# A change to a kernel

A Trainium2 kernel in Tile. Each change is traced through the code before it is run; then its result is given, and at the end why.

## The inputs

From the reference program:

~~~python
D_MODEL = 1024
BATCH = 1
SEQ = 1024
DEPTH = 2
DEC_BATCH = 1
DEC_SEQ = 64
PAST_LEN = 128
CHUNK = 64
N_A = DEPTH // 2
N_B = DEPTH - N_A
RMS_EPS = 1e-5
RW_HEAD = 64
RW_HEADS = D_MODEL // RW_HEAD
D_DECAY_LORA = 64
D_AAA_LORA = 64
D_GATE_LORA = 160
LNX_EPS = 64e-5
HEAD_DIM = 64
N_Q_HEADS = D_MODEL // HEAD_DIM
N_KV_HEADS = 4
GROUP = N_Q_HEADS // N_KV_HEADS
WINDOW = 128
WIN_CHUNKS = WINDOW // CHUNK
ROT_DIM = HEAD_DIM // 4
ROPE_THETA = 500000.0
ATTN_SCALE = 1.0 / math.sqrt(HEAD_DIM)
NEG_INF = -1e30
D_FF = ((8 * D_MODEL // 3 + 255) // 256) * 256
kernel_name = "yoco_rwkv7_swa_sink_stream_step"
_drawn_inputs = setup_inputs
def setup_inputs(seed: int = 0) -> dict:
    key = jax.random.key(seed)
    ks = iter(jax.random.split(key, 48))
    nrm = lambda shape, scale: jax.random.normal(next(ks), shape, jnp.float32) * scale
    gain = lambda shape: 1.0 + nrm(shape, 0.02)
    D = D_MODEL
    KVW = N_KV_HEADS * HEAD_DIM
    QW = N_Q_HEADS * HEAD_DIM
    return {
        "x_prompt": nrm((BATCH, SEQ, D), 1.0),
        "x_sample": nrm((DEC_BATCH, DEC_SEQ, D), 1.0),
        "state_wkv": nrm((N_A, DEC_BATCH, RW_HEADS, RW_HEAD, RW_HEAD), 0.5),
        "state_shift": nrm((N_A, DEC_BATCH, D), 1.0),
        "cache_k": nrm((DEC_BATCH, WINDOW, N_KV_HEADS, HEAD_DIM), 1.0),
        "cache_v": nrm((DEC_BATCH, WINDOW, N_KV_HEADS, HEAD_DIM), 1.0),
        "norm_mix": gain((DEPTH, D)),
        "norm_ffn": gain((DEPTH, D)),
        "rw_mu": jax.random.uniform(next(ks), (N_A, 6, D), jnp.float32),
        "rw_w_rkv": nrm((N_A, 3, D, D), D ** -0.5),
        "rw_w0": -1.5 + nrm((N_A, D), 1.0),
        "rw_w1": nrm((N_A, D, D_DECAY_LORA), D ** -0.5),
        "rw_w2": nrm((N_A, D_DECAY_LORA, D), 0.1 * D_DECAY_LORA ** -0.5),
        "rw_a0": nrm((N_A, D), 0.1),
        "rw_a1": nrm((N_A, D, D_AAA_LORA), D ** -0.5),
        "rw_a2": nrm((N_A, D_AAA_LORA, D), 0.5 * D_AAA_LORA ** -0.5),
        "rw_g1": nrm((N_A, D, D_GATE_LORA), D ** -0.5),
        "rw_g2": nrm((N_A, D_GATE_LORA, D), D_GATE_LORA ** -0.5),
        "rw_k_k": 0.85 + nrm((N_A, D), 0.02),
        "rw_k_a": gain((N_A, D)),
        "rw_r_k": nrm((N_A, RW_HEADS, RW_HEAD), 0.1),
        "rw_lnx_w": gain((N_A, D)),
        "rw_lnx_b": nrm((N_A, D), 0.02),
        "rw_w_o": nrm((N_A, D, D), D ** -0.5),
        "kv_norm": gain((D,)),
        "w_kv": nrm((D, 2 * KVW), D ** -0.5),
        "b_kv": nrm((2 * KVW,), 0.02),
        "w_q": nrm((N_B, D, QW), D ** -0.5),
        "b_q": nrm((N_B, QW), 0.02),
        "attn_sinks": nrm((N_B, N_KV_HEADS, GROUP), 1.0),
        "w_o": nrm((N_B, QW, D), QW ** -0.5),
        "b_o": nrm((N_B, D), 0.02),
        "ffn_w_in": nrm((DEPTH, D, 2 * D_FF), D ** -0.5),
        "ffn_w_out": nrm((DEPTH, D_FF, D), D_FF ** -0.5),
        "norm_final": gain((D,)),
    }
def setup_inputs(seed=0):
    import zlib
    import numpy as np
    out = dict(_drawn_inputs(seed))
    spreads = {}
    factors = {'norm_ffn': 2.966,
     'rw_w1': 6.173,
     'rw_w2': 5.738,
     'rw_k_k': 30.844,
     'rw_lnx_w': 4.653,
     'rw_lnx_b': 4.156,
     'kv_norm': 8.184,
     'b_kv': 8.128,
     'b_q': 8.0,
     'attn_sinks': 64.0,
     'b_o': 16.154,
     'norm_final': 23.221}
    for name, (base, spread) in spreads.items():
        noise = np.random.default_rng([zlib.crc32(name.encode()), seed]).standard_normal(out[name].shape)
        drawn = base * np.exp(spread * noise) if base else spread * noise
        out[name] = __import__('jax').numpy.asarray(drawn.astype(out[name].dtype))
    for name, factor in factors.items():
        out[name] = (out[name] * factor).astype(out[name].dtype)
    return out
~~~

## The kernel

This version passes the check below. Parts that the changes do not touch are left out, as marked.

~~~python
import math
from collections import deque, namedtuple
from contextlib import ExitStack
import concourse.bass as bass
import concourse.tile as tile
from concourse import mybir
from concourse._compat import with_exitstack
F32 = mybir.dt.float32
F32R = mybir.dt.float32r
AF = mybir.ActivationFunctionType
ALU = mybir.AluOpType
AX = mybir.AxisListType
PSUM = bass.MemoryType.PSUM
DRAM = bass.MemoryType.DRAM
EM05 = math.exp(-0.5)
LNX_EPS = 64e-5
def bc(ap, n):
    return ap.unsqueeze(len(ap.shape)).broadcast_to(list(ap.shape) + [n])
def mid(ap, n):
    return ap.unsqueeze(1).broadcast_to([ap.shape[0], n] + list(ap.shape[1:]))
class Two:
    def __init__(self, tc):
        self.tc, self.pe = tc, 0
    def at(self, pe, rest):
        self.pe, self.tc.cur_priority = int(pe * 1000000), int(rest * 1000000)
    def __enter__(self):
        self.rest, self.tc.cur_priority = self.tc.cur_priority, self.pe
    def __exit__(self, *a):
        self.pe, self.tc.cur_priority = self.tc.cur_priority, self.rest
        return False
class Rwkv:
    def __init__(self, tc, sb, ps, cst, scr):
        self.tc, self.nc, self.sb, self.ps, self.c, self.scr = tc, tc.nc, sb, ps, cst, scr
        self.n = 0
        self.two = Two(tc)
    def t(self, shape, tag, bufs=1, dt=F32):
        self.n += 1
        return self.sb.tile(shape, dt, name=f"r_{tag}_{self.n}", tag=tag, bufs=bufs)
    def p(self, shape, tag, bufs):
        self.n += 1
        return self.ps.tile(shape, F32, name=f"p_{tag}_{self.n}", tag=tag, bufs=bufs)
    def pp(self):
        return self.p([128, 512], "rp", 2)
    def pc(self):
        return self.p([128, 512], "rc", 2)
    def mm(self, *a, **k):
        with self.two:
            self.nc.tensor.matmul(*a, **k)
    def tr(self, *a):
        with self.two:
            self.nc.tensor.transpose(*a)
    def tmp(self, n=64):
        return self.t([128, 8, 65], "rt", 3)[:, :, :n]
    def start(self):
        nc = self.nc
        self.W = self.sb.tile([128, 8, 64], F32, name="W", tag="W", bufs=1)
        nc.gpsimd.memset(self.W, 0.0)
    def prep(self, ch):
        nc, c = self.nc, self.c
        V, S, G = nc.vector, nc.scalar, nc.gpsimd
        r = self.t([128, 8, 64], "r_r")
        k = self.t([128, 8, 64], "r_k")
        a = self.t([128, 8, 64], "r_a")
        s = self.t([128, 8, 64], "r_s", 2)
        flat = lambda x: x.rearrange("p a b -> p (a b)")
        for x, n in ((s, "s"), (k, "k"), (a, "a"), (r, "r")):
            nc.sync.dma_start(flat(x), self.scr[n][ch])
        kkr, sq = self.tmp(), self.tmp()
        G.tensor_tensor(out=kkr, in0=k, in1=bc(c["k_k"], 64), op=ALU.mult)
        S.activation(sq, kkr, AF.Square)
        pn = self.pp()[0:64, 0:16].rearrange("p (par j) -> p par j", par=2)
        for j in range(8):
            self.mm(pn[:, :, j], lhsT=sq[:, j, :], rhs=c["bd"][:, 0:128:64], start=True, stop=True)
        n4 = self.t([128, 32], "n4")
        for q in range(4):
# ... lines 76 to 81 left out
        IP, P = s, self.tmp(65)
# ... lines 83 to 85 left out
        S.activation(IP, s, AF.Exp, scale=-1.0)
        PC = self.t([128, 8], "PC", 3)
        V.tensor_copy(PC, P[:, :, 63])
        AR = self.t([128, 8, 2, 64], "AR", 3)
        BK = self.t([128, 8, 2, 64], "BK")
        V.tensor_tensor(out=AR[:, :, 1, :], in0=r, in1=P, op=ALU.mult)
        kp = self.t([128, 8, 64], "rkr")
        V.scalar_tensor_tensor(out=kp, in0=a, scalar=-1.0, in1=bc(c["k_a"], 64), op0=ALU.add, op1=ALU.mult)
        V.scalar_tensor_tensor(out=kp, in0=kp, scalar=1.0, in1=k, op0=ALU.add, op1=ALU.mult)
        V.tensor_tensor(out=BK[:, :, 1, :], in0=kp, in1=IP, op=ALU.mult)
        V.tensor_tensor(out=a, in0=a, in1=kkr, op=ALU.mult)
        V.tensor_tensor(out=BK[:, :, 0, :], in0=a, in1=IP, op=ALU.mult)
        V.scalar_tensor_tensor(out=AR[:, :, 0, :], in0=kkr, scalar=-1.0, in1=Pex, op0=ALU.mult, op1=ALU.mult)
        G.tensor_tensor(out=kp, in0=kp, in1=r, op=ALU.mult)
        G.tensor_tensor(out=kp, in0=kp, in1=bc(c["r_k"], 64), op=ALU.mult)
        X = self.t([128, 16, 128], "G", 2)
        flat2 = lambda x: x.rearrange("p a b -> p (a b)")
        for g in range(2):
            ps = [self.pp().rearrange("p (a b) -> p a b", a=4) for _ in range(2)]
            for i in range(4):
                for par in range(2):
                    h = slice(64 * par, 64 * par + 64)
                    self.mm(ps[par][:, i, :], lhsT=flat2(BK[h, 4 * g + i]), rhs=flat2(AR[h, 4 * g + i]), start=True, stop=True)
            for par in range(2):
                V.tensor_tensor(out=X[:, 8 * par + 4 * g:8 * par + 4 * g + 4, :], in0=ps[par], in1=mid(c["mask"], 4), op=ALU.mult)
        vf = self.t([128, 8, 64], "vf", 3)
        nc.sync.dma_start(flat(vf), self.scr["v"][ch])
        pb = self.pp()
        self.mm(pb, lhsT=c["bd"], rhs=flat(kp), start=True, stop=True)
        V.tensor_tensor(out=flat(vf), in0=pb, in1=flat(vf), op=ALU.mult)
        return dict(AR=AR, BK=BK, X=X, PC=PC, vf=vf, nl=nl)
    def prep2(self, d):
        nc = self.nc
        V, S = nc.vector, nc.scalar
        AR, X = d["AR"], d["X"]
        d["W"] = self.inverse(X, d["nl"])
        Xh = X.rearrange("p (par j) t -> p j par t", par=2)
        V.tensor_copy(Xh[0:64, :, 0, 0:64], AR[0:64, :, 0, :])
        S.copy(Xh[0:64, :, 1, 0:64], AR[64:128, :, 0, :])
        flat2 = lambda x: x.rearrange("p a b -> p (a b)")
        BT = d["BT"] = self.t([128, 16, 64], "BT")
        ps = [self.pp().rearrange("p (a b) -> p a b", a=8) for _ in range(2)]
        for i in range(8):
            for par in range(2):
                h = slice(64 * par, 64 * par + 64)
                self.tr(ps[par][:, i, :], flat2(d["BK"][h, i]), self.c["id"][h, h])
        for par in range(2):
            S.copy(BT[:, 8 * par:8 * par + 8, :], ps[par])
    def inverse(self, X, nl):
        nc, c = self.nc, self.c
        V, S, G = nc.vector, nc.scalar, nc.gpsimd
        W = self.W
        Xh = X.rearrange("p (par j) t -> p j par t", par=2)
        st = self.t([128, 1024], "f4", 2)
        for q in range(4):
            d = 32 * (q % 2)
            src = Xh[d:d + 32, :, q // 2, d:d + 32].rearrange("p j t -> p t j").unsqueeze(2).broadcast_to([32, 32, 4, 8])
            S.copy(st[32 * q:32 * q + 32].rearrange("p (t g j) -> p t g j", g=4, j=8), src)
        N12 = self.t([128, 8, 32], "in12")
        S.copy(N12[0:32], Xh[0:32, :, 0, 32:64])
        S.copy(N12[64:96], Xh[0:32, :, 1, 32:64])
        NL = self.t([128, 1024], "f4", 2)
        V.transpose(out=NL, in_=st)
        NL = NL.rearrange("p (a b) -> p a b", a=32)
        V.tensor_tensor(out=NL, in0=NL, in1=mid(nl, 32), op=ALU.mult)
        one = NL.rearrange("p a b -> p (a b)")[:, 32:1024:66]
        ev = NL.rearrange("p (a two) b -> p a two b", two=2)
        Z = self.t([128, 1024], "f4", 2).rearrange("p (h c r b) -> p h c r b", h=2, c=4, r=4)
        tm = Z.rearrange("p h c r b -> p (h c r b)")[:, 0:512].rearrange("p (a b) -> p a b", b=32)
# ... lines 155 to 170 left out
        XL = Z[:, :, 0]
        q4 = lambda x: x.rearrange("p h r (q f) -> p h (r q) f", f=4)[:, :, :, 0:2]
        V.tensor_copy(q4(XL), q4(Z[:, :, 3]))
        xe = XL.rearrange("p h r (a two) -> p h r a two", two=2)
# ... lines 175 to 178 left out
        XD, WD, QT = D3[:, 0], D3[:, 1], D3[:, 2]
        for h in range(2):
            XO = Z[:, h, 1].rearrange("p a b -> p (a b)")
            V.transpose(out=XO, in_=XL[:, h].rearrange("p a b -> p (a b)"))
        for h in range(2):
            XO = Z[:, h, 1].rearrange("p a b -> p (a b)").rearrange("p (r g j) -> p j r g", r=4, g=4)
# ... lines 185 to 190 left out
        ps = self.pc()[:, 0:256].rearrange("p (a b) -> p a b", a=8)
        for j in range(8):
            for lo in (0, 64):
                self.mm(ps[lo + 32:lo + 64, j, :], lhsT=N12[lo:lo + 32, j, :], rhs=XD[lo:lo + 32, j, :],
                                 start=True, stop=True)
        S.copy(QT[32:64], ps[32:64])
        V.tensor_copy(QT[96:128], ps[96:128])
        ps = self.pc()[:, 0:256].rearrange("p (a b) -> p a b", a=8)
        for j in range(8):
            for lo in (32, 96):
                self.mm(ps[lo - 32:lo, j, :], lhsT=QT[lo:lo + 32, j, :], rhs=WD[lo:lo + 32, j, :],
                                 start=True, stop=True)
        S.copy(W[0:32, :, 32:64], ps[0:32])
        V.tensor_copy(W[64:96, :, 32:64], ps[64:96])
        return W
    def chain(self, ch, d, M):
        nc = self.nc
        V, S, G = nc.vector, nc.scalar, nc.gpsimd
        sv = self.t([128, 16, 64], "sv")
        nc.sync.dma_start(sv[64:128].rearrange("p a b -> p (a b)"), self.scr["vt"][ch * 64:ch * 64 + 64, :])
        svh = sv.rearrange("p (j par) v -> p j par v", par=2)
        V.tensor_copy(svh[0:64, :, 0, :], M[0:64])
        S.copy(svh[0:64, :, 1, :], M[64:128])
        E = lambda x: x.rearrange("p (a b) -> p a b", a=8)
        Y, U0p = E(self.p([128, 512], "ry", 1)), E(self.pc())
        X, BT, W = d["X"], d["BT"], d["W"]
        heads = [(i, i // 2, slice(64 * (i % 2), 64 * (i % 2) + 64)) for i in range(16)]
        for i, j, h in heads:
            self.mm(U0p[h, j, :], lhsT=X[:, 8 * (i % 2) + j, 0:64], rhs=sv[:, i, :], start=True, stop=True)
        for i, j, h in heads:
            self.mm(Y[h, j, :], lhsT=d["AR"][h, j, 1, :], rhs=M[h, j, :], start=j == 0, stop=False)
        U0 = self.t([128, 8, 64], "yc")
        S.copy(U0, U0p)
        Up = E(self.pc())
        for i, j, h in heads:
            self.mm(Up[h, j, :], lhsT=W[h, j, :], rhs=U0[h, j, :], start=True, stop=True)
        V.tensor_copy(svh[0:64, :, 0, :], Up[0:64])
        S.copy(svh[0:64, :, 1, :], Up[64:128])
        Sp = E(self.pc())
        for i, j, h in heads:
            self.mm(Sp[h, j, :], lhsT=BT[:, 8 * (i % 2) + j, :], rhs=sv[:, i, :], start=True, stop=True)
        for i, j, h in heads:
            self.mm(Y[h, j, :], lhsT=X[:, 8 * (i % 2) + j, 64:128], rhs=sv[:, i, :], start=False, stop=j == 7)
        Mn = self.t([128, 8, 64], "M", 2)
        V.tensor_tensor(out=Mn, in0=Sp, in1=M, op=ALU.add)
        V.tensor_tensor(out=Mn, in0=Mn, in1=bc(d["PC"], 64), op=ALU.mult)
        return Mn, Y
    def post(self, ch, d, Y):
        nc, c = self.nc, self.c
        V, S, G = nc.vector, nc.scalar, nc.gpsimd
        flat = lambda x: x.rearrange("p a b -> p (a b)")
        vf, g = d["vf"], self.t([128, 8, 64], "g")
        nc.sync.dma_start(flat(g), self.scr["g"][ch])
        G.tensor_tensor(out=vf, in0=vf, in1=bc(c["lnx_b"], 64), op=ALU.add)
        G.tensor_tensor(out=vf, in0=vf, in1=g, op=ALU.mult)
        G.tensor_tensor(out=g, in0=g, in1=bc(c["lnx_w"], 64), op=ALU.mult)
        sm = self.t([128, 4, 8], "sm", 2)
        V.tensor_reduce(out=sm[:, 0, :], in_=Y, axis=AX.X, op=ALU.add)
        V.tensor_scalar(out=sm[:, 0, :], in0=sm[:, 0, :], scalar1=-1.0 / 64, scalar2=None, op0=ALU.mult)
        yc = self.t([128, 8, 64], "yc")
        V.tensor_tensor(out=yc, in0=Y, in1=bc(sm[:, 0, :], 64), op=ALU.add)
        S.activation(Y, yc, AF.Square)
        V.tensor_reduce(out=sm[:, 1, :], in_=Y, axis=AX.X, op=ALU.add)
        V.tensor_scalar(out=sm[:, 2, :], in0=sm[:, 1, :], scalar1=1.0 / 64, scalar2=LNX_EPS, op0=ALU.mult, op1=ALU.add)
        G.tensor_tensor(out=sm[:, 3, :], in0=sm[:, 2, :], in1=c["power"], op=ALU.pow)
        G.tensor_tensor(out=yc, in0=yc, in1=bc(sm[:, 3, :], 64), op=ALU.mult)
        for j in range(8):
            self.tr(Y[0:64, j, :], yc[0:64, j, :], c["id"][0:64, 0:64])
            self.mm(Y[64:128, j, :], lhsT=yc[64:128, j, :], rhs=c["id"][64:128, 64:128], start=True, stop=True)
        V.tensor_tensor(out=g, in0=Y, in1=g, op=ALU.mult)
        V.tensor_tensor(out=vf, in0=g, in1=vf, op=ALU.add)
        nc.sync.dma_start(self.scr["z"][ch], flat(vf))
LOW = (2.5, 4.5)
D, T_P, T_S, NCH = 1024, 1024, 64, 17
NF = 22
RMS_EPS = 1e-5
TA, TB, TBJ = 512, 576, 580
SOFF = 516
SCALE = 0.125
VEC = ("norm_mix0 norm_mix1 norm_ffn0 norm_ffn1 kv_norm norm_final mu0 mu1 mu2 mu3 mu4 mu5 "
       "a0 k_k k_a r_k lnx_w lnx_b b_q b_o shift b_kv sinks").split()
RING, EXTRA, EARLY = 11, 4, 13
Pair = namedtuple("Pair", "tag hi lo")
class Dense:
    def __init__(self, tc, sb, ps, c):
        self.tc, self.nc, self.sb, self.ps, self.c = tc, tc.nc, sb, ps, c
        self.n = self.turn = 0
        self.more = self.esb = None
        self.mixed = []
        self.spare, self.early = deque("x" * RING), deque()
    def t(self, shape, tag, bufs, dt=F32, sb=None):
        self.n += 1
        return (sb or self.sb).tile(shape, dt, name=f"{tag}_{self.n}", tag=tag, bufs=bufs)
    def st(self, w=584):
        return self.t([128, w], "st", 4)
    def tmp(self):
        return self.t([128, 580], "es", 4, sb=self.esb) if self.esb else self.st()
    def hx(self):
        return self.t([128, 584], "hx", 8)
    def bank(self):
        self.n += 1
        return self.ps.tile([128, 512], F32, name=f"dp_{self.n}", tag="dp", bufs=3)
    def raw(self):
        return self.t([128, 512], "wr", 3)
    def weight(self, src, rows=128, raw=None):
        return [self.piece(src[:, o:min(o + 512, src.shape[1])], rows, raw) for o in range(0, src.shape[1], 512)]
    def piece(self, src, rows=128, raw=None):
        nc = self.nc
        n = src.shape[1]
        hi, lo = self.t([128, 512], "wh", 6, F32R), self.t([128, 512], "wl", 6, F32R)
        self.turn += 1
        x, h, l = (raw or self.raw)()[:rows, :n], hi[:rows, :n], lo[:rows, :n]
        nc.sync.dma_start(x, src)
        nc.scalar.copy(h, x)
        (nc.gpsimd if self.turn % 3 == 0 else nc.vector).tensor_tensor(out=l, in0=x, in1=h, op=ALU.subtract)
        return h, l
    @staticmethod
    def part(w, o, n):
        h, l = w[o // 512]
        o %= 512
        return h[:, o:o + n], l[:, o:o + n]
    def pair(self, late=False):
        t = (self.early if self.early and not (late and self.spare) else self.spare).popleft()
        pool, bufs = {"x": (self.sb, RING), "m": (self.more, EXTRA), "e": (self.esb, EARLY)}[t]
        return Pair(t, *[self.t([128, 580], t + n, bufs, F32R, pool) for n in "hl"])
    def free(self, *pairs):
        for p in pairs:
            if p.tag != "e":
                self.spare.append(p.tag)
            elif self.esb:
                self.early.append(p.tag)
    def split(self, x, rows=128, eng=None, late=False):
        T = x.shape[1] if len(x.shape) == 2 else x.shape[1] * x.shape[2]
        p = self.pair(late)
        hi, lo = p.hi[:rows, :T], p.lo[:rows, :T]
        if len(x.shape) == 3:
            hi, lo = (y.rearrange("p (c t) -> p c t", t=64) for y in (hi, lo))
        self.nc.scalar.copy(hi, x)
        (eng or self.nc.vector).tensor_tensor(out=lo, in0=x, in1=hi, op=ALU.subtract)
        return p
    def mm(self, ps, parts):
        last = len(parts) - 1
        for i, (wh, wl, xh, xl) in enumerate(parts):
            self.nc.tensor.matmul(ps, lhsT=wh, rhs=xh, start=i == 0, stop=False)
            self.nc.tensor.matmul(ps, lhsT=wh, rhs=xl, start=False, stop=False)
            self.nc.tensor.matmul(ps, lhsT=wl, rhs=xh, start=False, stop=i == last)
    def full(self, src, xs, groups, evac):
        w = self.weight(src)
        for off, n in groups:
            ps = self.bank()[:, :n]
            self.mm(ps, [(*self.part(w, k * 128, 128), x.hi[:, off:off + n], x.lo[:, off:off + n]) for k, x in enumerate(xs)])
            evac(off, n, ps)
    def first(self, ws, xs, groups, evac):
        (off, n), = groups
        ps = [self.bank()[:, :n] for _ in ws]
        for k, x in enumerate(xs):
            for w, p in zip(ws, ps):
                (wh, wl), xh, xl = self.part(w, k * 128, 128), x.hi[:, off:off + n], x.lo[:, off:off + n]
                self.nc.tensor.matmul(p, lhsT=wh, rhs=xh, start=k == 0, stop=False)
                self.nc.tensor.matmul(p, lhsT=wl, rhs=xh, start=False, stop=False)
                self.nc.tensor.matmul(p, lhsT=wh, rhs=xl, start=False, stop=k == 7)
        for j, p in enumerate(ps):
            evac(j, off, n, p)
    def low(self, src, M, tag):
        nc, w = self.nc, self.t([128, 8, 2, M], tag, 1, F32R, self.esb)
        n = min(8, 512 // M)
        for k in range(0, 8, n):
            x, q = self.raw()[:, :n * M], slice(k, k + n)
            nc.sync.dma_start(x, src[:, k * M:k * M + n * M])
            x = x.rearrange("p (k m) -> p k m", m=M)
            nc.scalar.copy(w[:, q, 0, :], x)
            nc.vector.tensor_tensor(out=w[:, q, 1, :], in0=x, in1=w[:, q, 0, :], op=ALU.subtract)
        return w
    def low_banks(self, tag, groups):
        self.n += len(groups)
        return [self.ps.tile([128, 512], F32, name=f"lp_{self.n}_{i}", tag=tag, bufs=2) for i in range(len(groups))]
    def low_step(self, ps, w, k, x, groups):
        M = w.shape[3]
        wk = w[:, k].rearrange("p s m -> p (s m)")
        parts = [(0, 2 * M, x.hi), (0, M, x.lo)] if M <= 64 else [(0, M, x.hi), (M, 2 * M, x.hi), (0, M, x.lo)]
        if k == 7:
            parts.reverse()
        for (o, n), p in zip(groups, ps):
            for i, (a, b, y) in enumerate(parts):
                self.nc.tensor.matmul(p[:b - a, :n], lhsT=wk[:, a:b], rhs=y[:, o:o + n],
                                      start=k == 0 and i == 0, stop=k == 7 and i == len(parts) - 1)
    def low_sum(self, p, M, n):
        t = (self.t([128, 290], "ls", 2, sb=self.esb) if n <= 290 else self.tmp())[:M, :n]
        self.nc.scalar.copy(t, p[M:2 * M, :n])
        self.nc.vector.tensor_tensor(out=t, in0=p[:M, :n], in1=t, op=ALU.add)
        return t
    def behind(self, i, before):
        info = mybir.DependencyInfo(mybir.DependencyClass.Sync, mybir.DependencyReason.DATA)
        self.tc.add_manual_dep(i.ins, before.ins.name, info, reason="order")
    def stack(self, t, x, q):
        n = x.shape[0]
        self.nc.scalar.copy(t[:n, q], x)
        self.nc.vector.tensor_tensor(out=t[n:2 * n, q], in0=x, in1=t[:n, q], op=ALU.subtract)
class Norm:
    def __init__(self, dn, T, fast=False):
        self.dn, self.T, self.fast, self.k = dn, T, fast, 0
        self.blocks = [(b, o, min(128, T - o)) for b, o in enumerate(range(0, T, 128))]
    def add(self, x):
        dn, T, nc, k = self.dn, self.T, self.dn.nc, self.k
        self.k += 1
        if k == 0:
            self.acc = dn.t([128, 584], "lo", 2)
            nc.vector.tensor_tensor(out=self.acc[:, :T], in0=x, in1=x, op=ALU.mult)
            return
        sq = dn.tmp()
        nc.scalar.activation(sq[:, :T], x, AF.Square)
        e = nc.vector if self.fast or k in (2, 4, 6, 7) else nc.gpsimd
        e.tensor_tensor(out=self.acc[:, :T], in0=self.acc[:, :T], in1=sq[:, :T], op=ALU.add)
    def finish(self):
        dn, T, nc, c = self.dn, self.T, self.dn.nc, self.dn.c
        rn = dn.t([128, 8], "rn", 2)
        ps = dn.bank()
        for b, o, n in self.blocks:
            nc.tensor.matmul(ps[:n, b:b + 1], lhsT=self.acc[:, o:o + n], rhs=c["ones"][:, 0:1], start=True, stop=True)
        out = self.rs = dn.t([128, 584], "rstd", 1)
        full = T // 128
        for r, q in ((128, slice(0, full)), (T % 128, slice(full, full + 1))):
            if r and q.stop > q.start:
                nc.scalar.activation(rn[:r, q], ps[:r, q], AF.Sqrt, scale=1.0 / D, bias=c["eps_r"][:r])
                nc.vector.reciprocal(out=rn[:r, q], in_=rn[:r, q])
        dgs = dn.t([128, 584], "lo", 2)
        f, r = 128 * full, T % 128
        nc.vector.tensor_tensor(out=dgs[:, :f].rearrange("p (b q) -> p b q", q=128), in0=mid(c["id"], full), in1=bc(rn[:, 0:full], 128), op=ALU.mult)
        if r:
            nc.vector.tensor_scalar(out=dgs[:r, f:T], in0=c["id"][:r, :r], scalar1=rn[:r, full:full + 1], scalar2=None, op0=ALU.mult)
        yield
        for g, w, n in ((0, f, 128), (f, r, r)):
            if w:
                p = dn.bank()
                nc.tensor.matmul(p[:, :w], lhsT=c["ones"][:n, :], rhs=dgs[:n, g:g + w], start=True, stop=True)
                nc.scalar.copy(out[:, g:g + w], p[:, :w])
def go(job, *sides):
    for _ in job:
        for s in sides:
            next(s, None)
    for s in sides:
        for _ in s:
            pass
def several(n, gen):
    while True:
        for _ in range(n):
            if next(gen, gen) is gen:
                return
        yield
@with_exitstack
def tile_stream_step(ctx: ExitStack, tc: tile.TileContext, I, O):
    nc = tc.nc
    V, S, G = nc.vector, nc.scalar, nc.gpsimd
    cp = ctx.enter_context(tc.tile_pool(name="const", bufs=1))
    sb = ctx.enter_context(tc.tile_pool(name="dense", bufs=1))
    ps = ctx.enter_context(tc.tile_pool(name="psum", bufs=1, space=PSUM))
    dp = ctx.enter_context(tc.tile_pool(name="scratch", bufs=1, space=DRAM))
# ... lines 448 to 451 left out
    def load(half):
        hs = []
        for j in range(8):
            h = dn.hx()
            nc.sync.dma_start(h[:, 1:513], xin[half][:, j, :512])
            if half == "B":
                nc.sync.dma_start(h[:, SOFF + 1:SOFF + 65], xin[half][:, j, 512:576])
                G.memset(h[:, 513:SOFF + 1], 0.0)
            hs.append(h)
        return hs
    def const(n):
        c[n] = cp.tile(list(I[n].shape), F32, name="c_" + n, tag=n)
        nc.sync.dma_start(c[n], I[n])
    for n, w, x in (("eps_r", 1, RMS_EPS), ("power", 8, -0.5)):
        c[n] = cp.tile([128, w], F32, name=n, tag=n)
        G.memset(c[n], x)
    S.activation(cp.tile([128, 1], F32, name="warm", tag="warm"), c["eps_r"], AF.Sqrt)
    hA = load("A")
    const("id")
    vecs = cp.tile([128, 8 * len(VEC)], F32, name="vecs", tag="vecs")
    nc.sync.dma_start(vecs, I["vecs"])
    vec = {n: vecs[:, 8 * i:8 * i + 8] for i, n in enumerate(VEC)}
    c.update({n: vec[n] for n in ("k_k", "k_a", "r_k", "lnx_w", "lnx_b")})
    c["ones"] = cp.tile([128, 128], F32, name="ones", tag="ones")
    G.memset(c["ones"], 1.0)
    mu1 = cp.tile([128, 48], F32, name="mu1", tag="mu1")
    i0 = 8 * VEC.index("mu0")
    V.tensor_scalar(out=mu1, in0=vecs[:, i0:i0 + 48], scalar1=-1.0, scalar2=1.0, op0=ALU.mult, op1=ALU.add)
    scr = {n: dp.tile([NCH, 128, 512], F32, name="s_" + n, tag="s_" + n) for n in ("r", "k", "a", "g", "v", "z", "s")}
    scr["vt"] = dp.tile([NCH * 64, D], F32, name="s_vt", tag="s_vt")
    hlast = cp.tile([128, 8], F32, name="hlast", tag="hlast")
    shout = cp.tile([128, 2, 8], F32, name="shout", tag="shout")
    def put(name, half, j, stg):
        c0 = halves[half][2]
        dst = scr[name][c0:c0 + 8, :, j * 64:j * 64 + 64].rearrange("c p t -> p c t")
        nc.sync.dma_start(dst, stg[:, 0:512].rearrange("p (c t) -> p c t", t=64))
        if half == "B":
            nc.sync.dma_start(scr[name][16, :, j * 64:j * 64 + 64], stg[:, SOFF:SOFF + 64])
    def inputs(half, hs):
# ... lines 491 to 493 left out
        T = TA if half == "A" else TBJ
# ... lines 495 to 506 left out
        for j, h in enumerate(hs):
            if j in pool:
                G.tensor_tensor(out=h[:, 1:T + 1], in0=h[:, 1:T + 1], in1=rs[:, :T], op=ALU.mult)
            else:
                i = V.scalar_tensor_tensor(out=h[:, 1:T + 1], in0=h[:, 1:T + 1], scalar=vec["norm_mix0"][:, j:j + 1], in1=rs[:, :T],
                                           op0=ALU.mult, op1=ALU.mult)
                if half == "A" and j:
                    dn.behind(i, dn.mixed[j - 1])
            if half == "A":
# ... lines 516 to 526 left out
    def mix(hs, m, T, xs, late):
        for j, h in enumerate(hs):
            x = dn.tmp()[:, :T]
            S.activation(x, h[:, 1:T + 1], AF.Identity, scale=mu1[:, 8 * m + j:8 * m + j + 1])
            dn.mixed.append(V.scalar_tensor_tensor(out=x, in0=h[:, 0:T], scalar=vec[f"mu{m}"][:, j:j + 1], in1=x, op0=ALU.mult, op1=ALU.add))
            xs.append(dn.split(x, eng=G if j % (2 if T == TA else 4) else V, late=late))
            yield
    copy_out = {"A": V.tensor_copy, "B": S.copy}
    mixed = {"A": (TA, [(0, 512)]), "B": (TBJ, [(0, 290), (290, 290)])}
    def streamed(hs, half, name, step):
        for k, _ in enumerate(mixes(half, hs, name)):
            yield
            step(k, xs[half + name][k])
            dn.free(xs[half + name][k])
    def decay(half, hs):
        T, groups = mixed[half]
        c0 = halves[half][2]
        ps = dn.low_banks("rp", groups)
        yield from streamed(hs, half, "w", lambda k, x: dn.low_step(ps, low["w1"], k, x, groups))
        y = dn.pair(late=half == "B")
        for (o, n), p in zip(groups, ps):
            x, q = dn.low_sum(p, 64, n), slice(o, o + n)
            S.activation(x, x, AF.Tanh)
            dn.stack(y.hi, x, q)
# ... lines 551 to 553 left out
        def summed(hh, ch, n, sg):
            acc, out = dn.bank(), dn.st()
            for j in range(4):
                nc.tensor.matmul(acc[:, j * n:j * n + n], lhsT=sg[:n, j * 128:j * 128 + 128], rhs=c["tri"][:n, :n], start=True, stop=True)
            copy_out[half](out[:, :4 * n].rearrange("p (c j t) -> p c j t", j=4, t=64), acc[:, :4 * n].rearrange("p (j c t) -> p c j t", j=4, t=64))
            nc.sync.dma_start(scr["s"][ch:ch + n // 64, :, hh * 256:hh * 256 + 256].rearrange("c p f -> p c f"),
                              out[:, :4 * n].rearrange("p (c f) -> p c f", f=256))
# ... lines 561 to 564 left out
        for hh in range(2):
# ... lines 566 to 573 left out
            for b, (o, ch, n) in enumerate(blocks):
                p, sg = dn.bank(), dn.st()
                nc.tensor.matmul(p[:n, :], lhsT=y.hi[:, o:o + n], rhs=wa, start=True, stop=False)
                nc.tensor.matmul(p[:n, :], lhsT=y.lo[:97, o:o + n], rhs=wb[:97], start=False, stop=True)
                S.activation(sg[:n, :512], p[:n, :], AF.Sigmoid)
                if old:
# ... lines 580 to 585 left out
    def rate(half, hs, two):
        T, groups = mixed[half]
        ps = dn.low_banks("rc", groups)
        yield from streamed(hs, half, "a", lambda k, x: dn.low_step(ps, low["a1"], k, x, groups))
        two.append(dn.pair(late=half == "B"))
        y = two[0].hi
        for (o, n), p in zip(groups, ps):
            dn.stack(y, dn.low_sum(p, 64, n), slice(o, o + n))
        yield
        for j in range(8):
            if j % 2 == 0:
# ... lines 597 to 600 left out
                V.tensor_tensor(out=wb[:64], in0=x, in1=wa[:64], op=ALU.subtract)
            stg, m = dn.st(), slice(j % 2 * 128, j % 2 * 128 + 128)
            for o, n in groups:
                p = dn.bank()[:, :n]
                nc.tensor.matmul(p, lhsT=wa[:, m], rhs=y[:, o:o + n], start=True, stop=False)
                nc.tensor.matmul(p, lhsT=wb[:64, m], rhs=y[:64, o:o + n], start=False, stop=True)
                S.activation(stg[:, o:o + n], p, AF.Sigmoid, bias=vec["a0"][:, j:j + 1])
            put("a", half, j, stg)
            yield
    def gate(half, hs, two):
        T, groups = mixed[half]
        pa, pb = (dn.low_banks(t, groups) for t in ("rp", "rc"))
        def step(k, x):
            dn.low_step(pa, low["g1a"], k, x, groups)
            dn.low_step(pb, low["g1b"], k, x, groups)
        yield from streamed(hs, half, "g", step)
        sga, gb = dn.t([128, 584], "lo", 2), two[0].lo
        for (o, n), a, b in zip(groups, pa, pb):
            S.activation(sga[:, o:o + n], a[:, :n], AF.Sigmoid)
            x = dn.low_sum(b, 32, n)
            S.activation(x, x, AF.Sigmoid)
            dn.stack(gb, x, slice(o, o + n))
            S.copy(gb[64:96, o:o + n], x)
        ga = dn.split(sga[:, :T], late=half == "B")
        yield
        for j in range(8):
            if j % 2 == 0:
                x, wa, wb = dn.raw(), *(dn.t([128, 512], t, 6, F32R) for t in ("wh", "wl"))
                a, b = slice(0, 256), slice(256, 512)
                nc.sync.dma_start(x[:, a], I["g2a"][:, j * 128:j * 128 + 256])
                nc.sync.dma_start(x[:32, b], I["g2b"][:, j * 128:j * 128 + 256])
# ... lines 632 to 637 left out
            for o, n in groups:
                p, q = dn.bank()[:, :n], slice(o, o + n)
                nc.tensor.matmul(p, lhsT=wa[:96, 256 + m:256 + m + 128], rhs=gb[:96, q], start=True, stop=False)
                nc.tensor.matmul(p, lhsT=wa[:, m:m + 128], rhs=ga.hi[:, q], start=False, stop=False)
                nc.tensor.matmul(p, lhsT=wa[:, m:m + 128], rhs=ga.lo[:, q], start=False, stop=False)
# ... lines 643 to 653 left out
                nc.tensor.transpose(p[:, b * 128:b * 128 + 128], stg[:, b * 128:b * 128 + 128], c["id"])
# ... lines 655 to 660 left out
                nc.tensor.transpose(p[:64, :128], stg[:, SOFF:SOFF + 64], c["id"])
# ... lines 662 to 685 left out
    def all(gen):
        for _ in gen:
            pass
    def take(n, gen):
        for _ in range(n):
            next(gen, None)
            yield
    def both(*gens):
        while [g for g in gens if next(g, g) is not g]:
            yield
    def held(gen):
        for _ in range(8):
            while not dn.spare:
                yield
            next(gen)
            yield
    def wait(n):
        for _ in range(n):
            yield
    def chain(*gens):
        for g in gens:
            yield from g
    def mixed_in(half, get, xs, res):
        T, groups, c0 = halves[half]
        for j in range(8):
            x = get()[:, :T]
            nc.sync.dma_start(x.rearrange("p (c t) -> p c t", t=64),
                              scr["z"][c0:c0 + T // 64, :, j * 64:j * 64 + 64].rearrange("c p t -> p c t"))
            xs.append(dn.split(x))
            nc.sync.dma_start(x, xin[half][:, j, :])
            res.append(x)
            yield
    def mix_out(half, xs, norm):
        T, groups, c0 = halves[half]
        for j, x in enumerate(norm.x):
            dn.full(I["rwo"][j], xs, groups,
                    lambda o, n, p: V.tensor_tensor(out=x[:, o:o + n], in0=p, in1=x[:, o:o + n], op=ALU.add))
            norm.add(x)
            if j == 7:
                dn.free(*xs)
            yield
    def fresh(half, x, fast=False):
        n = Norm(dn, halves[half][0], fast)
        n.x, n.rs = x, None
        return n
    def normed(norm, gain, xs):
        T = norm.T
        if norm.rs is None:
            yield from norm.finish()
            yield
        for j in range(8):
            x = dn.st()[:, :T]
            V.scalar_tensor_tensor(out=x, in0=norm.x[j][:, :T], scalar=vec[gain][:, j:j + 1], in1=norm.rs[:, :T],
                                   op0=ALU.mult, op1=ALU.mult)
            xs.append(dn.split(x, eng=G if j % 2 else V))
            yield
    class Ffn:
        def __init__(self, half, l, x, xs, keep=1):
            self.l, self.x, self.xs, self.keep, self.acts = l, x, xs, keep, {}
            self.T, self.groups, _ = halves[half]
# ... lines 746 to 782 left out
        def main(self):
            for f in range(NF):
                self.up(f)
                if f % 2 == 0 and 0 < f <= NF - 2 * self.keep:
                    all(self.down(f - 2))
                yield
        def rest(self, norm):
            def add(m, _):
                norm.add(self.x[m][:, :self.T])
            for f in range(NF - 2 * self.keep, NF, 2):
                yield from self.down(f, after=add if f == NF - 2 else None)
    def final(half, norm, x, o=0):
        yield from norm.finish()
        rs = norm.rs
        yield
        n = norm.T
        for j in range(8):
            y = x[j][:, o:o + n]
            V.scalar_tensor_tensor(out=y, in0=y, scalar=vec["norm_final"][:, j:j + 1], in1=rs[:, :n], op0=ALU.mult, op1=ALU.mult)
            nc.sync.dma_start(O["y" + half][:, j, o:o + n], y)
            yield
    def prio(p):
        tc.cur_priority = int(p * 1000000)
    prio(0)
    ectx = ExitStack()
    dn.esb = ectx.enter_context(tc.tile_pool(name="early", bufs=1, side="right"))
# ... lines 809 to 811 left out
    first = inputs("A", hA)
# ... lines 813 to 818 left out
    two = {"A": [], "B": []}
# ... lines 820 to 833 left out
    rsb = rctx.enter_context(tc.tile_pool(name="rwkv", bufs=1, side="right"))
# ... lines 835 to 837 left out
    M = rw.t([128, 8, 64], "M", 2)
    G.memset(M, 0.0)
    def recur(chunks, M, base, low):
# ... lines 841 to 843 left out
        for i, ch in enumerate(chunks):
# ... lines 845 to 849 left out
            M, Y = rw.chain(ch, d, M)
# ... lines 851 to 857 left out
    M = recur(range(8), M, 1, LOW[0])
# ... lines 859 to 867 left out
    M = recur(range(8, 16), M, 3, LOW[1])
    nc.sync.dma_start(O["wkv_p"], M.rearrange("p a b -> p (a b)"))
    M = rw.t([128, 8, 64], "M", 2)
    nc.sync.dma_start(M.rearrange("p a b -> p (a b)"), I["s0"])
    M = recur([16], M, 3.5, LOW[1] + 0.4)
# ... lines 873 to 879 left out
    F = Ffn("A", 0, xA, x0)
    all(F.main())
    rctx.close()
    asb = ctx.enter_context(tc.tile_pool(name="attn", bufs=1, side="right"))
    A = Attention(tc, asb, ps, c, dn, vec, I, O)
    dn.more = asb
# ... lines 886 to 903 left out
    F = Ffn("B", 0, xB, x0)
# ... lines 905 to 921 left out
    F = Ffn("A", 1, xA, x0, keep=2)
# ... lines 923 to 931 left out
    F = Ffn("B", 1, xB, x0)
# ... lines 933 to 939 left out
class Attention:
    def __init__(self, tc, sb, ps, c, dn, vec, I, O):
        self.tc, self.nc, self.sb, self.ps, self.c, self.dn, self.vec, self.I, self.O = tc, tc.nc, sb, ps, c, dn, vec, I, O
        nc = self.nc
        t = lambda shape, n: sb.tile(shape, F32, name=n, tag=n, bufs=1)
        self.kT, self.kS = t([128, 2, T_P], "kT"), t([128, 2, 192], "kS")
        self.v, self.vC, self.vS = t([128, 8, 256], "vtok"), t([128, 256], "vC"), t([64, 256], "vS")
        self.swapped = t([128, 576], "swapped")
        nc.gpsimd.memset(self.swapped, 0.0)
        nc.sync.dma_start(self.kS[:, :, 0:128], I["ck"])
        nc.sync.dma_start(self.vC, I["cv"])
        self.n = 0
    def t(self, shape, tag, bufs):
        self.n += 1
        return self.sb.tile(shape, F32, name=f"a_{tag}_{self.n}", tag=tag, bufs=bufs)
    def rope(self, x, dst, T, groups, cs):
        nc, t = self.nc, self.swapped
        for a in (0, 64):
            nc.sync.dma_start(t[a:a + 8, :T], x[a + 8:a + 16, :T])
            nc.sync.dma_start(t[a + 8:a + 16, :T], x[a:a + 8, :T])
        nc.vector.tensor_tensor(out=t[:, :T], in0=t[:, :T], in1=cs[:, 1, :T], op=ALU.mult)
        for o, n, to in dst:
            a, b, y = cs[:, 0, o:o + n], t[:, o:o + n], x[:, o:o + n]
            if len(to.shape) == 3:
                a, b, y = (z.rearrange("p (c t) -> p c t", t=64) for z in (a, b, y))
            nc.gpsimd.tensor_tensor(out=to, in0=y, in1=a, op=ALU.mult)
            nc.vector.tensor_tensor(out=to, in0=to, in1=b, op=ALU.add)
    def angles(self, half, T):
        cs = self.t([128, 2, 576], "cs", 1)
        self.nc.sync.dma_start(cs[:, :, :T], self.I["cs" + half])
        return cs
    def keys(self, half, xs, hv, cs):
        nc, dn, I, O = self.nc, self.dn, self.I, self.O
# ... lines 973 to 983 left out
                nc.tensor.transpose(p[:, b * 128:b * 128 + 128], stg[:, b * 128:b * 128 + 128], self.c["id"])
# ... lines 985 to 987 left out
                nc.tensor.transpose(p[:64, :128], stg[:, 512:576], self.c["id"])
# ... lines 989 to 1010 left out
    def queries(self, half, xs, hv, cs):
        T, groups, _ = hv
        q = self.q = self.t([128, 9, 8, 64], "q", 1)
        yield from self.late(self.I["wq"], 8, xs, groups, "b_q",
                             lambda j, stg: self.rope(stg, [(0, T, q[:, :T // 64, j, :])], T, groups, cs))
    def attend(self, half):
        for i in range(8 if half == "A" else 9):
            self.chunk(half, i, self.q)
    def chunk(self, half, i, q):
        nc, dn, c = self.nc, self.dn, self.c
        V, S, G = nc.vector, nc.scalar, nc.gpsimd
# ... lines 1022 to 1031 left out
        for m in range(2):
            sc = []
            mx = self.t([128, 6, 4], "mx", 2)
            for par in range(2):
                self.n += 1
                p = self.ps.tile([128, 512], F32, name=f"sc_{self.n}", tag="rc", bufs=2)[:, :2 * nk].rearrange("p (a k) -> p a k", a=2)
# ... lines 1038 to 1049 left out
            P = []
# ... lines 1051 to 1061 left out
            po = self.ps.tile([128, 512], F32, name=f"po_{self.n}", tag="ry", bufs=1)[:, :256]
            for par in range(2):
# ... lines 1064 to 1068 left out
                pt = self.ps.tile([128, 512], F32, name=f"pt_{self.n}", tag="rp", bufs=2).rearrange("p (s g q) -> p s g q", s=2, g=2)
# ... lines 1070 to 1072 left out
                        nc.tensor.transpose(pt[0:n, si, g, :], e[:, g, at:at + n], c["id"])
# ... lines 1074 to 1080 left out
    def outputs(self, hv, xs):
        T, q = hv[0], self.q
        for j in range(8):
            xs.append(self.dn.split(q[:, :T // 64, j, :]))
            yield
    def out(self, xs, x, hv, norm):
        nc, dn, I = self.nc, self.dn, self.I
        T, groups, _ = hv
        for j in range(8):
            dn.full(I["wo"][j], xs, groups,
                    lambda o_, n, p: nc.vector.scalar_tensor_tensor(
                        out=x[j][:, o_:o_ + n], in0=p, scalar=self.vec["b_o"][:, j:j + 1], in1=x[j][:, o_:o_ + n],
                        op0=ALU.add, op1=ALU.add))
            norm.add(x[j][:, :T])
            if j == 7:
                dn.free(*xs)
            yield
# ... lines 1098 to 1102 left out
    tiles = lambda w: w.reshape(8, 128, -1, 128).transpose(2, 1, 0, 3).reshape(-1, 128, 1024)
# ... lines 1104 to 1138 left out
def _constants():
# ... lines 1140 to 1144 left out
    mask = np.tile(np.concatenate([exc, inc], 1), (2, 1))
# ... lines 1146 to 1150 left out
    def cs(pos):
        ang = pos.astype(f32)[:, None] * inv[None, :]
        out = np.zeros((128, 2, len(pos)), f32)
        out[:, 0] = 1
        for b in (0, 8, 64, 72):
            out[b:b + 8, 0], out[b:b + 8, 1] = np.cos(ang).T, np.sin(ang).T * (1 if b % 64 else -1)
        return out
# ... lines 1158 to 1160 left out
_OUT = {"yA": (128, 8, 512), "yB": (128, 8, 576), "wkv_p": (128, 512), "wkv_s": (128, 512), "shift_p": (128, 8), "shift_s": (128, 8),
        "k_p": (128, 2, 128), "k_s": (128, 2, 128), "v_p": (128, 256), "v_s": (128, 256)}
def _unlay(o):
    import numpy as np
    tok = lambda x: x.transpose(2, 1, 0).reshape(-1, D)
    yA, yB = tok(o["yA"]), tok(o["yB"])
    wkv = lambda x: x.reshape(2, 64, 8, 64).transpose(2, 0, 3, 1).reshape(1, 1, 16, 64, 64)
    key = lambda x: x.transpose(2, 1, 0).reshape(1, 128, 4, 64)
    val = lambda x: x.reshape(1, 128, 4, 64)
    sh = lambda x: x.T.reshape(1, 1, D)
    r = (np.concatenate([yA, yB[:512]], 0)[None], yB[512:][None], wkv(o["wkv_p"]), sh(o["shift_p"]), key(o["k_p"]), val(o["v_p"]),
         wkv(o["wkv_s"]), sh(o["shift_s"]), key(o["k_s"]), val(o["v_s"]))
    return tuple(np.ascontiguousarray(x) for x in r)
def kernel(**inputs):
    import concourse.bacc as _bacc
    import concourse.tile as _tile
    from concourse.bass_utils import run_bass_kernel_spmd as _run
    nc = _bacc.Bacc("TRN2", target_bir_lowering=False, num_devices=1)
    arrays = _lay(inputs)
    I = {n: nc.dram_tensor("in_" + n, x.shape, mybir.dt.from_np(x.dtype), kind="ExternalInput").ap() for n, x in arrays.items()}
    O = {n: nc.dram_tensor("out_" + n, s, F32, kind="ExternalOutput").ap() for n, s in _OUT.items()}
    with _tile.TileContext(nc, schedule_with_timeline_sim=True) as tc:
        tile_stream_step(tc, I, O)
    r = _run(nc, [{"in_" + n: x for n, x in arrays.items()}], core_ids=[0])
    return _unlay({n: r.results[0]["out_" + n] for n in _OUT})
~~~

## The check

Each version is built for the chip and then run in the instruction-level simulator with its race detector on. The run must end, and the outputs must be finite and agree with the reference within bounds. A version can fail by a data race, a semaphore race, a deadlock, NaN or inf, wrong values, a read of memory that it has not written, or a refusal by the build. The simulator fills memory that was never written with NaN and refuses most reads of bytes that still belong to an earlier tile. Tile gives a tile its slot at its first write; tiles of one tag take their slots in the order in which the code first writes them, while other ready work may be reordered; a deadlock over slots is found when the kernel is built.

## Change 1, to the kernel above

~~~diff
--- before.py
+++ after.py
@@ -45,7 +45,7 @@
         return self.p([128, 512], "rc", 2)
     def mm(self, *a, **k):
         with self.two:
-            self.nc.tensor.matmul(*a, **k)
+            return self.nc.tensor.matmul(*a, **k)
     def tr(self, *a):
         with self.two:
             self.nc.tensor.transpose(*a)
@@ -124,13 +124,11 @@
         S.copy(Xh[0:64, :, 1, 0:64], AR[64:128, :, 0, :])
         flat2 = lambda x: x.rearrange("p a b -> p (a b)")
         BT = d["BT"] = self.t([128, 16, 64], "BT")
-        ps = [self.pp().rearrange("p (a b) -> p a b", a=8) for _ in range(2)]
-        for i in range(8):
-            for par in range(2):
-                h = slice(64 * par, 64 * par + 64)
-                self.tr(ps[par][:, i, :], flat2(d["BK"][h, i]), self.c["id"][h, h])
-        for par in range(2):
-            S.copy(BT[:, 8 * par:8 * par + 8, :], ps[par])
+        for g in range(2):
+            ps = self.pp()
+            for i in range(4):
+                self.tr(ps[:, 128 * i:128 * i + 128], flat2(d["BK"][:, 4 * g + i]), self.c["id"])
+            S.copy(flat2(BT[:, 8 * g:8 * g + 8, :]), ps)
     def inverse(self, X, nl):
         nc, c = self.nc, self.c
         V, S, G = nc.vector, nc.scalar, nc.gpsimd
@@ -217,20 +215,27 @@
         heads = [(i, i // 2, slice(64 * (i % 2), 64 * (i % 2) + 64)) for i in range(16)]
         for i, j, h in heads:
             self.mm(U0p[h, j, :], lhsT=X[:, 8 * (i % 2) + j, 0:64], rhs=sv[:, i, :], start=True, stop=True)
-        for i, j, h in heads:
-            self.mm(Y[h, j, :], lhsT=d["AR"][h, j, 1, :], rhs=M[h, j, :], start=j == 0, stop=False)
+        out = lambda j, par: Y[64 * (j % 2):64 * (j % 2) + 64, j // 2 * 2 + par, :]
+        def seen(par):
+            h = slice(64 * par, 64 * par + 64)
+            return [self.mm(out(j, par), lhsT=d["AR"][h, j, 1, :], rhs=M[h, j, :], start=par == 0 and j < 2, stop=False) for j in range(8)]
+        even = seen(0)
         U0 = self.t([128, 8, 64], "yc")
         S.copy(U0, U0p)
         Up = E(self.pc())
         for i, j, h in heads:
             self.mm(Up[h, j, :], lhsT=W[h, j, :], rhs=U0[h, j, :], start=True, stop=True)
+        odd = seen(1)
+        info = mybir.DependencyInfo(mybir.DependencyClass.Sync, mybir.DependencyReason.DATA)
+        self.tc.add_manual_dep(odd[0].ins, even[-1].ins.name, info, reason="rows")
         V.tensor_copy(svh[0:64, :, 0, :], Up[0:64])
         S.copy(svh[0:64, :, 1, :], Up[64:128])
         Sp = E(self.pc())
         for i, j, h in heads:
-            self.mm(Sp[h, j, :], lhsT=BT[:, 8 * (i % 2) + j, :], rhs=sv[:, i, :], start=True, stop=True)
-        for i, j, h in heads:
-            self.mm(Y[h, j, :], lhsT=X[:, 8 * (i % 2) + j, 64:128], rhs=sv[:, i, :], start=False, stop=j == 7)
+            self.mm(Sp[h, j, :], lhsT=BT[:, i, :], rhs=sv[:, i, :], start=True, stop=True)
+        for q in range(0, 8, 2):
+            for j, par in ((q, 0), (q + 1, 0), (q, 1), (q + 1, 1)):
+                self.mm(out(j, par), lhsT=X[:, 8 * par + j, 64:128], rhs=sv[:, 2 * j + par, :], start=False, stop=q == 6 and par == 1)
         Mn = self.t([128, 8, 64], "M", 2)
         V.tensor_tensor(out=Mn, in0=Sp, in1=M, op=ALU.add)
         V.tensor_tensor(out=Mn, in0=Mn, in1=bc(d["PC"], 64), op=ALU.mult)
@@ -254,9 +259,8 @@
         V.tensor_scalar(out=sm[:, 2, :], in0=sm[:, 1, :], scalar1=1.0 / 64, scalar2=LNX_EPS, op0=ALU.mult, op1=ALU.add)
         G.tensor_tensor(out=sm[:, 3, :], in0=sm[:, 2, :], in1=c["power"], op=ALU.pow)
         G.tensor_tensor(out=yc, in0=yc, in1=bc(sm[:, 3, :], 64), op=ALU.mult)
-        for j in range(8):
-            self.tr(Y[0:64, j, :], yc[0:64, j, :], c["id"][0:64, 0:64])
-            self.mm(Y[64:128, j, :], lhsT=yc[64:128, j, :], rhs=c["id"][64:128, 64:128], start=True, stop=True)
+        for q in range(0, 8, 2):
+            self.tr(flat(Y[:, q:q + 2, :]), flat(yc[:, q:q + 2, :]), c["id"])
         V.tensor_tensor(out=g, in0=Y, in1=g, op=ALU.mult)
         V.tensor_tensor(out=vf, in0=g, in1=vf, op=ALU.add)
         nc.sync.dma_start(self.scr["z"][ch], flat(vf))
~~~

### Trace

1. The hunks in order.
 - `mm` now returns the result of `nc.tensor.matmul`.
 - `prep2`: sixteen half-height transposes into two `rp` banks become eight 128x128 transposes, four per `rp` bank; `BT`'s middle index is laid out anew.
 - `chain`, Y part: `Y[h, j, :]` becomes `out(j, par)`; the AR matmuls split into `even` (before U0) and `odd` (after the Up matmuls); start flags change; one manual dependency is added.
 - `chain`, tail: Sp reads `BT[:, i, :]`; the X matmuls into Y get a new order, new outputs and a new stop flag.
 - `post`: eight transposes plus eight identity matmuls become four 128x128 transposes in the `ry` bank.

2. `mm`: a `return` inside `with self.two:` still runs `__exit__`, so the two priorities are swapped back. The instruction handle is used as `odd[0].ins` and `even[-1].ins.name`, the same form as `behind`, where a vector instruction's return value is used. The lists `even` and `odd` hold eight handles each. Closed as far as the printed code goes.

3. `prep2` layout. `BK` is [128, 8, 2, 64]: partition 64*par+channel, then j, then B/K, then token. `flat2(d["BK"][:, 4 * g + i])` is [128, 128]. Its transpose has partition (B/K, token) and column 64*par+channel.
 - g=0, i=0: j=0, bank columns 0..127, copied into BT rows 0 and 1, that is heads (0, par 0) and (0, par 1).
 - g=0, i=3: j=3, columns 384..511, BT rows 6 and 7.
 - g=1, i=3: j=7, BT rows 14 and 15.
 So BT row is 2*j+par. `heads` has i with j = i // 2 and par = i % 2, so `BT[:, i, :]` is the wanted block, and sv[:, i] has U in partitions 0..63 (against B) and v in 64..127 (against K). Contents agree.

4. Are `prep2`'s operands legal? Output is fp32 [128, 128] in a 2 KiB bank, and four of them fill its 512 columns exactly. `c["id"]` is used elsewhere as the identity of 128-row transposes, so it has the size. All 128 partitions of `BK` are written in `prep` (`BK[:, :, 0, :]` and `BK[:, :, 1, :]`). The copy is [128, 512] to [128, 512] on ScalarE from PSUM to SBUF. Each transpose may clear the bank's bits, but nothing there accumulates, and data is kept. `rp` has two slots and each g uses one, first written in code order. Closed.

5. Y layout in `chain`. `out(j, par)` is partitions 64*(j%2).., slot j // 2 * 2 + par.
 - (0,0): partitions 0..63, slot 0. (1,0): 64..127, slot 0. (0,1): 0..63, slot 1.
 - (5,0): 64..127, slot 4. (7,1): 64..127, slot 7.
 The map j, par to (half, slot) is one-to-one over 2x8 blocks, so all of Y is written and nothing collides. AR and X write the same `out(j, par)`; the X operand is `X[:, 8 * par + j, 64:128]` with `sv[:, 2 * j + par, :]`, the old head. Values are summed per head as before.

6. Written-bits. Could a start flag erase a finished block? By the Trainium skill's PSUM page, a start clears bits over the whole bank on the quadrants written, and later matmuls without it overwrite where bits are clear. Start is set only for par 0, j=0 (quadrants 0 and 1) and j=1 (quadrants 2 and 3), the first matmul in each. For j=2..7 and all odd blocks the columns are fresh, bits clear, so they overwrite and set. The X matmuls then add on set bits. The odd blocks start False on every j, so nothing is cleared after the first two. Closed, given issue order, which step 7 tests.

7. Row tiles. `even` contracts partitions 0..63, `odd` contracts 64..127, and both now write the same bank and quadrants: (0,0) and (0,1) both reach partitions 0..63. The skill's PSUM page says that different row tiles writing one bank and quadrant at once collide, and that software must order them. Is it ordered? `self.tc.add_manual_dep(odd[0].ins, even[-1].ins.name, info, reason="rows")` has class Sync, so odd[0] waits for the completion of even[-1], j=7. By the skill's TensorE page matmuls start and complete in program order, so even[0..6] are finished as well. Can odd[1..7] slip ahead of odd[0]? They write the same Y bank, and Tile gives two TensorE accesses of one bank within a tensor queue order, so they stand behind odd[0] and its wait. Within `even` the row tile is one and only the column tiles 0 and 64 differ, which may share the bank on disjoint partitions. Closed.

8. From odd to the X matmuls: X contracts all 128 partitions, so it needs array rows 64..127 that odd occupies. It is not a second tile that can run beside it. Sixteen Sp matmuls of full height stand between in code, and the X matmuls wait on the sv copies. In-order matmuls cover the accumulation. The Up matmuls write another bank (`rc`), and each of their row tiles has its own quadrants (`Up[h, j, :]` with row h). Closed.

9. Stop: the last trip q=6 goes (6,0), (7,0), (6,1), (7,1); stop falls on (6,1) for partitions 0..63 and on (7,1) for 64..127, the last write of each half. Hardware ignores it by the skill, and the vector reduce of Y follows every matmul by bank dependency. Closed.

10. `post`. The reductions, the mean and the power act per (partition, slot), which is still one token of one head, 64 values. Then the transpose of yc[:, q:q+2, :]: partition (j%2, token), column (par, value) for the two slots q+par. The result is partition 64*par+value, column 64*(j%2)+token, in `Y[:, q:q + 2, :]`, so slot q+j%2 = j.
 - q=0: j=0 and 1. q=4: j=4 and 5. q=6: j=6 and 7.
 This is the [par+channel, j, token] layout of `g` and `vf`. `flat` joins contiguous dims. The Square result in Y is read by `V.tensor_reduce` before the transposes overwrite it, on the same bank and so serialized. One full-height row tile replaces two. Closed.

11. Slots and waits. `yc` with one slot is still first written by U0, then by post's yc. Y's first write is still `even`, ahead of U0. Odd reads M and AR later than before, but M is also read by the later `Mn` add, and AR has three slots with releases after all accessors. The manual wait points backward on PE, and even needs nothing from Up, so no cycle forms. Tile sizes are unchanged. The calls in `recur` are partly left out; the printed `rw.chain(ch, d, M)` returns Y as before.

12. Weighing: no layout, flag or order fault was met. The riskiest new access is the odd group writing quadrants just written by the even row tile; the Sync dependency on `even[-1]`, together with queue order in the bank, closes it. What remains open is whether the builder keeps that same-engine wait as written. The forecast is that the version passes.

Verdict before the run: it passes the check (chance of passing: 87 in 100).

### Result

The version failed with a data race.

~~~text
PsumBankConflict: PSUM bank conflict (core 0): PE WRITE(p_ry_55_2823) and the earlier PE WRITE(p_ry_55_2823) both use PSUM bank 7, partitions 0-31, and nothing orders them: the earlier instruction is PE instruction #1050 and engine PE is only synchronized with PE instructions through #1028. PSUM collision: two Tensor Engine matmuls from different row tiles (stationary operands at SBUF partitions 0 and 64, tiling mode 64x64) write the same PSUM bank quadrant (partitions 0-63 and 0-63) without ordering. The PE array runs different row tiles of one tiling mode concurrently; on trn2 this is NRT error 1004 (PSUM_COLLISION) at 4 or more fp32 columns per matmul and silently wrong sums at 1-2 columns.
Prior Instruction I-2847 :  PE Matmult out=[dt.float32@p_ry_55_2823_set+384:[[512, 64], [1, 64]]] in=[dt.float32@r_M_1_2525_set+384:[[512, 64], [1, 64]], dt.float32@r_AR_13_2562_set+832:[[1024, 64], [1, 64]]] start_tensor_calc=False stop_tensor_calc=False tile_size=(64, 64) tile_position=(0, 0) 
Current Instruction I-2868 :  PE Matmult out=[dt.float32@p_ry_55_2823_set+64:[[512, 64], [1, 64]]] in=[dt.float32@r_M_1_2525_set+32768:[[512, 64], [1, 64]], dt.float32@r_AR_13_2562_set+65600:[[1024, 64], [1, 64]]] start_tensor_calc=False stop_tensor_calc=False tile_size=(64, 64) tile_position=(64, 0) 
~~~

## Trying a fix

The prior matmul writes `p_ry` at +384 from `M` +384 and `AR` +832 = 6*128+64: `even`, j=6, slot 6, row tile 0. The current one writes +64 from `M` +32768 = 64*512: `odd[0]`, slot 1, row tile 64. Both reach partitions 0-63 of bank 7 through `out(j, par)`; before the change each row tile had its own quadrants. Step 7 named this hazard but took `add_manual_dep(odd[0].ins, even[-1].ins.name, ...)` for a completion wait. PE is synchronized only through #1028, below #1050, so no effective wait came of that same-engine edge, and queue order does not separate row tiles. A repair needs a completion passed through another engine. A ScalarE read of Y between the groups supplies it by ordinary tracking; a second Y bank would exceed the eight already allotted.

~~~diff
--- before.py
+++ after.py
@@ -220,13 +220,12 @@
             h = slice(64 * par, 64 * par + 64)
             return [self.mm(out(j, par), lhsT=d["AR"][h, j, 1, :], rhs=M[h, j, :], start=par == 0 and j < 2, stop=False) for j in range(8)]
-        even = seen(0)
+        seen(0)
         U0 = self.t([128, 8, 64], "yc")
+        S.copy(U0[:, 0, 0:1], Y[:, 6, 0:1])
         S.copy(U0, U0p)
         Up = E(self.pc())
         for i, j, h in heads:
             self.mm(Up[h, j, :], lhsT=W[h, j, :], rhs=U0[h, j, :], start=True, stop=True)
-        odd = seen(1)
-        info = mybir.DependencyInfo(mybir.DependencyClass.Sync, mybir.DependencyReason.DATA)
-        self.tc.add_manual_dep(odd[0].ins, even[-1].ins.name, info, reason="rows")
+        seen(1)
         V.tensor_copy(svh[0:64, :, 0, :], Up[0:64])
         S.copy(svh[0:64, :, 1, :], Up[64:128])
~~~

The copy reads slot 6, which j=6 and j=7 have filled on all partitions. Tile serializes two engines in one bank, so the copy waits for the even matmuls and every odd matmul waits for the copy. `S.copy(U0, U0p)` then overwrites the borrowed column, so no value or space changes. Y's slot is still taken before U0's, so no cycle appears. The risks are a read inside an open accumulation group and another fault hidden behind this one. Chance of passing: 86 in 100.

The patched version stopped with an error in the simulator.

~~~text
RuntimeError: Attempt to read from psum tensor p_ry_55_2823 but that data is in the middle of an accumulation group. 
~~~

### A second try, on top of the first

The run shows that the first try's patch fell short. The diagnosis of the row-tile conflict was not contradicted, but the ordering route is refused: `S.copy(U0[:, 0, 0:1], Y[:, 6, 0:1])` reads `p_ry_55_2823` while its accumulation group is open. The even matmuls start it at j=0 and j=1 with `stop=False`; the stop comes only in the X loop, at q=6, par 1. So this try passes the completion wait through another engine without touching Y. Both groups share an SBUF tile instead: even reads `AR[0:64, j, 1, :]`, odd reads `AR[64:128, j, 1, :]`. An in-place VectorE copy of token 63 over all 128 partitions and all j must follow every even read, and every odd matmul must follow the copy.

~~~diff
--- before.py
+++ after.py
@@ -222,5 +222,5 @@
         seen(0)
         U0 = self.t([128, 8, 64], "yc")
-        S.copy(U0[:, 0, 0:1], Y[:, 6, 0:1])
+        V.tensor_copy(d["AR"][:, :, 1, 63], d["AR"][:, :, 1, 63])
         S.copy(U0, U0p)
         Up = E(self.pc())
~~~

The copy overwrites bytes that all eight even matmuls read, so VectorE waits for them; all eight odd matmuls read its output, so PE waits for VectorE. Thus every even write is complete before any odd write, in whatever order other work is placed. The fp32 values stay the same, no tile or slot is added, and Y is left alone until its stop. The risks are trouble with an exact in-place copy, or a later fault still hidden. Chance of passing: 88 in 100.

The patched version passed the check.

The run confirms that every even write now completes before any odd write and that the in-place copy keeps the values; the patched version was not run on a chip. The patch cures the fault and keeps every part of the change except the manual dependency, which it replaces. It adds one VectorE instruction to each call of `chain`, and the odd row tile now waits for that copy and so for the even one. The first try's "A repair needs a completion passed through another engine" was too narrow: an output layout that keeps the two row tiles in separate quadrants, as the old kernel's did, needs no such wait. The printed code shows no other place to mend.

## Why change 1 failed

The rule is stated by the message and the Trainium skill's PSUM page: TensorE writes from different row tiles of one tiling mode into one bank and quadrant must be ordered. The first try met a second rule, which belongs to the simulator: PSUM data is not read while its accumulation group is open. The hardware itself allows a synchronised read of a partial sum in the middle of a group.

The old kernel wrote `Y[h, j, :]` from rows `h`, so each row tile kept its own quadrants.

On a chip, an overlap at 64 columns gives error 1004. Whether the two would overlap in this schedule is not run.

The trace in hindsight. Step 7 went wrong. It asked the right question and named the right hazard, then closed it with "so odd[0] waits for the completion of even[-1]". That took the class `Sync` to yield a semaphore wait even though both instructions sit on PE. The printed code did not show that: the diff's edge joins two PE matmuls, while the `behind` call printed in `inputs` joins two VectorE instructions and protects no row tiles.

Step 7's use of program-order completion to reach even[0..6] is sound, but it helps only behind a real wait. The TensorE page lets row tiles overlap in time while still completing in order, so that order alone does not separate two row tiles.

Step 2 compared the call with `behind` for form only. Step 12 was wrong that no order fault was met; it repeated that the dependency with queue order "closes it", left this very wait open in the next sentence, and still forecast a pass. The layout and flag counts of steps 3 to 6 and 10 hold in the patched version, which keeps those lines and passed.

To carry over. When a change makes matmuls from different row tiles of one tiling mode write the same PSUM bank and quadrants, either keep the row tiles in separate banks or quadrants, or make the later group wait for the earlier group's completion, for example through another engine. A manual dependency between two TensorE instructions did not count as order here.
